# A change to a kernel

A Trainium2 kernel in raw Bass. Each change is traced through the code before it is run; then its result is given, and at the end why.

## The inputs

From the reference program:

~~~python
D_MODEL = 1024
BATCH = 1
SEQ = 1024
DEPTH = 1
DEC_BATCH = 8
DEC_SEQ = 8
PAST_LEN = 4096
PAGE_SIZE = 128
D_MIX = D_MODEL
D_ATTN = D_MIX // 2
D_CONV = D_MIX - D_ATTN
HEAD_DIM = 64
N_HEADS = D_ATTN // HEAD_DIM
N_IDX_HEADS = 8
IDX_DIM = 32
TOPK_MAX = 256
CONV_WIDTH = 3
D_FF = 4 * D_MODEL
N_BUCKETS = 32
MAX_DISTANCE = 128
Q_BLOCK = 128
EPS = 1e-6
ATTN_SCALE = HEAD_DIM ** -0.5
INDEX_SCALE = (IDX_DIM ** -0.5) * (N_IDX_HEADS ** -0.5)
SPLITS = (D_ATTN, D_ATTN, D_ATTN,
          N_IDX_HEADS * IDX_DIM, IDX_DIM,
          N_IDX_HEADS,
          D_CONV, D_CONV, D_CONV)
D_IN = sum(SPLITS)
kernel_name = "hymba_dsa_shortconv_decode_step"
_drawn_inputs = setup_inputs
def setup_inputs(seed: int = 0) -> dict:
    key = jax.random.key(seed)
    ks = jax.random.split(key, 20)
    n_pages = PAST_LEN // PAGE_SIZE
    in_use = DEC_BATCH * n_pages
    n_phys = in_use + max(1, in_use // 4)
    f32 = jnp.float32
    nrm = lambda k, shape, s=1.0: (jax.random.normal(k, shape, f32) * s)
    page_table = jax.random.permutation(ks[0], n_phys)[:in_use].reshape(DEC_BATCH, n_pages).astype(jnp.int32)
    return {
        "x_prompt": nrm(ks[1], (BATCH, SEQ, D_MODEL)),
        "x_sample": nrm(ks[2], (DEC_BATCH, DEC_SEQ, D_MODEL)),
        "cache_k": nrm(ks[3], (DEPTH, n_phys, PAGE_SIZE, N_HEADS, HEAD_DIM)),
        "cache_v": nrm(ks[4], (DEPTH, n_phys, PAGE_SIZE, N_HEADS, HEAD_DIM)),
        "cache_kidx": nrm(ks[5], (DEPTH, n_phys, PAGE_SIZE, IDX_DIM)),
        "state_conv": nrm(ks[6], (DEPTH, DEC_BATCH, CONV_WIDTH - 1, D_CONV)),
        "page_table": page_table,
        "rel_bias": nrm(ks[7], (N_BUCKETS, N_HEADS), 0.5),
        "g_mix": 1.0 + nrm(ks[8], (DEPTH, D_MODEL), 0.01),
        "w_in": nrm(ks[9], (DEPTH, D_MODEL, D_IN), D_MODEL ** -0.5),
        "conv_w": nrm(ks[10], (DEPTH, CONV_WIDTH, D_CONV), CONV_WIDTH ** -0.5),
        "w_out": nrm(ks[11], (DEPTH, D_MIX, D_MODEL), D_MIX ** -0.5),
        "g_mlp": 1.0 + nrm(ks[12], (DEPTH, D_MODEL), 0.01),
        "w_up": nrm(ks[13], (DEPTH, D_MODEL, D_FF), D_MODEL ** -0.5),
        "w_down": nrm(ks[14], (DEPTH, D_FF, D_MODEL), D_FF ** -0.5),
        "g_final": 1.0 + nrm(ks[15], (D_MODEL,), 0.01),
    }
def setup_inputs(seed=0):
    import zlib
    import numpy as np
    out = dict(_drawn_inputs(seed))
    spreads = {}
    factors = {}
    for name, (base, spread) in spreads.items():
        noise = np.random.default_rng([zlib.crc32(name.encode()), seed]).standard_normal(out[name].shape)
        drawn = base * np.exp(spread * noise) if base else spread * noise
        out[name] = __import__('jax').numpy.asarray(drawn.astype(out[name].dtype))
    for name, factor in factors.items():
        out[name] = (out[name] * factor).astype(out[name].dtype)
    return out
~~~

## The kernel

This version passes the check below. Parts that the changes do not touch are left out, as marked.

~~~python
from contextlib import ExitStack
import numpy as np
import concourse.bass as bass
from concourse import mybir
# ... lines 5 to 10 stand in the diff
U8 = mybir.dt.uint8
AX = mybir.AxisListType.X
ds = bass.ds
P = 128
D = 1024
KT = D // P
SEQ = 1024
NB = SEQ // P
DB, DS = 8, 8
SMP = DB * DS
TOK = SEQ + SMP
PAST, PAGE = 4096, 128
NPG = PAST // PAGE
NPAIR = NPG // 2
H, HD = 8, 64
IH, ID = 8, 32
DA = H * HD
# ... lines 28 to 36 left out
TILES = [(t * P, min(P, TOK - t * P)) for t in range((TOK + P - 1) // P)]
NT = len(TILES)
CH = [(0, 384), (384, 384), (768, TOK - 768)]
CW = 384
# ... lines 41 to 47 left out
SEGW = [(i + 1) * P for i in range(FIRST, NB)]
NEWC = 2 * NPG * P // 4
SEGW.append(NEWC + SMP)
NSEG = len(SEGW)
SEGO = [sum(SEGW[:s]) for s in range(NSEG)]
SMPSEG = NSEG - 1
SCW = sum(SEGW)
TIEBITS = 13
R_GMIX, R_GMLP, R_GFIN, R_CW, R_ST = 0, KT, 2 * KT, 3 * KT, 3 * KT + 3 * (DC // P)
NROWS = R_ST + DB * 2 * (DC // P)
K_ID, K_ONE, K_PAIR, K_M01, K_NF, K_CAUS, K_SQ = 0, 128, 256, 384, 448, 512, 768
KW = 776
def build_constants():
    import math
    r = np.arange(P)
# ... lines 63 to 73 left out
    seld = np.zeros((P, DB, P), np.uint16)
# ... lines 75 to 77 left out
    own_head = ((q[:, None] // DS) == (np.arange(DA)[None, :] // HD)) * one
# ... lines 79 to 97 left out
    col = np.arange(NEWC)
# ... lines 99 to 111 left out
UNITS = []
# ... lines 113 to 150 left out
def build(nc, a, outs):
    ctx = ExitStack()
    with ctx:
        def sem(name):
            return ctx.enter_context(nc.semaphore(name))
        arena = ctx.enter_context(nc.sbuf_tensor("arena", [P, 53200], F32))
        psum = ctx.enter_context(nc.psum_tensor("psum", [P, 8, 512], F32))
        btab = nc.dram_tensor("bias_scratch", [H, P, 383], F32).ap()
        wscr = nc.dram_tensor("wi_scratch", [SMP, IH], F32).ap()
        top = [0]
        def place(n, at=None):
            if at is None:
                at = top[0]
                top[0] += n
            return arena[:, at:at + n], at
        def v3(ap, **k):
            return ap.rearrange("p (a b) -> p a b", **k)
        xT_, XAT = place(KT * TOK)
        xT = v3(xT_, a=KT)
        nT_, NTAT = place(KT * TOK)
        nT = v3(nT_, a=KT)
        mixT_, MIXAT = place(KT * TOK)
        mixT = v3(mixT_, a=KT)
        const, _ = place(KW)
        ident = const[:, K_ID:K_ID + P]
        ones = const[:, K_ONE:K_ONE + P]
        pairsum = const[:, K_PAIR:K_PAIR + P]
        colsT, _ = place(NROWS)
        ints_, _ = place(64)
        ints = ints_.bitcast(I32)
        tieb, _ = place(16)
        sq_, SQAT = place(2 * CW)
        sq = v3(sq_, a=2)
        root, _ = place(CW)
        kiw_, _ = place(NT * NIDX)
        kiw = v3(kiw_, a=NT)
        wis_, _ = place(NT * IH)
        wis = v3(wis_, a=NT)
        bS_, _ = place(192)
        rbd, _ = place(8)
        rb31, _ = place(8)
        cnt2, _ = place(8)
        pgidx_, _ = place(2)
        pgidx = pgidx_.bitcast(I32)
        small, _ = place(64)
        eps = small[:, 0:1]
# ... lines 197 to 201 left out
        ptb_, _ = place(DB * NPG)
        ptb = ptb_.bitcast(I32)
        mm = small[:, 48:50]
        gm = small[:, 50:51]
        nmx = small[:, 52:56]
        rs8_, _ = place(16)
        rs8 = v3(rs8_, a=2)
        rinv8, _ = place(8)
        ulast_, _ = place(4 * 18)
        ulast = v3(ulast_, a=4)
        kT_, KTAT = place(4 * (TOK + 64))
        kT = v3(kT_, a=4)
        V_, VAT = place(NT * DA)
        V = v3(V_, a=NT)
        QIAT = top[0]
        qiT_, _ = place(2 * TOK)
        qiT = v3(qiT_, a=2)
        kiT4, _ = place(TOK)
        krow_, KRAT = place(2 * 512)
        krow = v3(krow_, a=2)
        kirep_, _ = place(2 * P, KRAT + 512)
        kirep = v3(kirep_, a=2)
        W0 = top[0]
        slab, _ = place(2 * KT * 512)
        slab = slab.rearrange("p (s k c) -> p s k c", s=2, k=KT)
        uw = 2 + SEQ + DB * (2 + DS)
# ... lines 228 to 233 stand in the diff
        ohp, _ = place(383, VAT + 1024)
        btsb, _ = place(383, VAT + 1408)
        ohs, _ = place(3072, KTAT)
        RQ_, _ = place(512, KTAT + 3072)
        RQ = RQ_.rearrange("p (q h r) -> p q h r", q=DS, h=H)
        kx, _ = place(4096, MIXAT)
        kiTc_, _ = place(4096, MIXAT + 4096)
        kiTc = v3(kiTc_, a=32)
        QiBD_, _ = place(2048, KTAT)
        QiBD = QiBD_.rearrange("p (b k h q) -> p b k h q", b=DB, k=4, h=IH)
        WB_, _ = place(1024, KTAT + 2048)
        WB = v3(WB_, a=DB)
        SEL_, _ = place(1024, KTAT + 3072)
        SEL = v3(SEL_, a=DB)
        wcol, _ = place(8, KTAT + 4096)
        relu_ = krow_
        relu = v3(relu_, a=2)
        urow_, _ = place(512, KRAT)
        SC, SCAT = place(SCW, XAT)
        seg = [SC[:, o:o + w] for o, w in zip(SEGO, SEGW)]
        junk = arena[:, XAT + SCW:XAT + SCW + 1584].bitcast(U8)
        eqb = arena[:, XAT + SCW + 1584:XAT + SCW + 2096].bitcast(BF16)
        assert SCW + 2096 <= KT * TOK
        RANK = arena[:, QIAT:QIAT + 1056].bitcast(U16)
        TZ = arena[:, QIAT + 1056:QIAT + 2112].bitcast(U16)
        cum = arena[:, QIAT + 2112:QIAT + 2624].bitcast(U16)
        TM = arena[:, QIAT:QIAT + 1056].bitcast(BF16)
        QB_, _ = place(2048, QIAT + 1056)
        QB = QB_.rearrange("p (b a c) -> p b a c", b=DB, a=4)
        pr_, _ = place(2048, W0)
        prob = v3(pr_, a=2)
        pT_, _ = place(2048, W0 + 2048)
        probT = pT_.rearrange("p (s k q) -> p s k q", s=2, k=NB)
        mnear_, _ = place(2048, W0 + 4096)
        mnear = mnear_.rearrange("p (h c) -> p h c", h=H)
        nbias_, _ = place(2048, W0 + 6144)
        nbias = nbias_.rearrange("p (h c) -> p h c", h=H)
        arow, _ = place(512, KRAT)
        rings = [place(4096, NTAT + 4096 * k)[0].rearrange("p (s k d) -> p s k d", s=4, k=2) for k in range(2)]
        kring, vring = rings
        KTb_, _ = place(2048, W0 + 8192)
        KTb = KTb_.rearrange("p (s a k) -> p s a k", s=4, a=4)
        LW = NPAIR * P + SMP
        L_, LAT = place(2 * LW, XAT + SEGO[SMPSEG])
        L = v3(L_, a=2)
        own_head_u = arena[:, LAT + 2 * LW:LAT + 2 * LW + DA // 2].bitcast(U16)
        own_head = arena[:, LAT + 2 * LW:LAT + 2 * LW + DA // 2].bitcast(BF16)
        assert SEGO[SMPSEG] + 2 * LW + DA // 2 <= KT * TOK
        seld_u = arena[:, KRAT + 512:KRAT + 1024].bitcast(U16)
        seld = v3(arena[:, KRAT + 512:KRAT + 1024].bitcast(BF16), a=DB)
        PTd_, _ = place(2 * 384, SQAT)
        PTd = v3(PTd_, a=2)
        od, _ = place(DA, NTAT + 8192)
        dst_, _ = place(32, SQAT + 768)
        dmax = v3(dst_[:, 0:18], a=2)
# ... lines 289 to 299 stand in the diff
        const_in, rows_in, ptab_in, pgidx_in = sem("const_in"), sem("rows_in"), sem("ptab_in"), sem("pgidx_in")
        rb_in, ohp_in, ohs_in, rows_turned = sem("rb_in"), sem("ohp_in"), sem("ohs_in"), sem("rows_turned")
        cols_ready, eps_set, x_turned, xt_dve = sem("cols_ready"), sem("eps_set"), sem("x_turned"), sem("xt_dve")
        xt_act, sq_ready, sq_used, root_ready = sem("xt_act"), sem("sq_ready"), sem("sq_used"), sem("root_ready")
        norm_ready, pj_ready, pj_act, pj_dve = sem("norm_ready"), sem("pj_ready"), sem("pj_act"), sem("pj_dve")
        kirep_ready, conv_done, v_ready, v_act = sem("kirep_ready"), sem("conv_done"), sem("v_ready"), sem("v_act")
        vst, kist, ust, dve_step = sem("vst"), sem("kist"), sem("ust"), sem("dve_step")
        act_step, wi_ready, wi_out, wi_in = sem("act_step"), sem("wi_ready"), sem("wi_out"), sem("wi_in")
        sel_in, ulast_ready, ulast_turned, urow_ready = sem("sel_in"), sem("ulast_ready"), sem("ulast_turned"), sem("urow_ready")
        ix_ready, ix_relu, ix_acc, causal_done = sem("ix_ready"), sem("ix_relu"), sem("ix_acc"), sem("causal_done")
        kx_in, kx_turned, kc_act, kc_dve = sem("kx_in"), sem("kx_turned"), sem("kc_act"), sem("kc_dve")
        wb_ready, qib_ready, si_ready, si_relu = sem("wb_ready"), sem("qib_ready"), sem("si_ready"), sem("si_relu")
        si_sum, sc_out, rank_in, sel_done = sem("si_sum"), sem("sc_out"), sem("rank_in"), sem("sel_done")
        rbd_ready, bt_ready = sem("rbd_ready"), sem("bt_ready")
        bt_sb, bt_out, nbias_in, bs_ready = sem("bt_sb"), sem("bt_out"), sem("nbias_in"), sem("bs_ready")
        bs_done, mnear_ready, lg_ready, lg_max = sem("bs_done"), sem("mnear_ready"), sem("lg_ready"), sem("lg_max")
        p_ready, pt_ready, pt_act, pt_dve = sem("p_ready"), sem("pt_ready"), sem("pt_act"), sem("pt_dve")
        pv_done, arow_ready, arow_turned, blk_done = sem("pv_done"), sem("arow_ready"), sem("arow_turned"), sem("blk_done")
        seld_in, pd_ready, pd_done, od_ready = sem("seld_in"), sem("pd_ready"), sem("pd_done"), sem("od_ready")
        rq_ready, mx_ready, kt_used = sem("rq_ready"), sem("mx_ready"), sem("kt_used")
        qb_ready, k_used, v_used, kt_ready = sem("qb_ready"), sem("k_used"), sem("v_used"), sem("kt_ready")
        kt_act, kt_dve, folded, l_done = sem("kt_act"), sem("kt_dve"), sem("folded"), sem("l_done")
        exp_done = sem("exp_done")
# ... lines 323 to 328 stand in the diff
        slab_in = [sem(f"slab_in{n}") for n in range(8)]
        kring_in = [sem(f"kring_in{s}") for s in range(4)]
        vring_in = [sem(f"vring_in{s}") for s in range(4)]
        kst = [sem("k_stored0"), sem("k_stored1")]
        yst = [sem("y_stored0"), sem("y_stored1")]
        block = ctx.enter_context(nc.Block())
        w_in_v = a["w_in"].rearrange("l (k p) c -> p (l k) c", p=P)
        w_up_v = a["w_up"].rearrange("l (k p) c -> p (l k) c", p=P)
        w_dn_v = a["w_down"].rearrange("l (f p) c -> p (l f) c", p=P)
# ... lines 338 to 359 left out
            ptc.append(tot)
            tot += 1 if n // H < 4 else 2
# ... lines 362 to 367 stand in the diff
                sp.dma_start(xrow[t][0:P, :], rows_of(xp, xs, t)).then_inc(x_in[t], 16)
            sp.dma_start(const, a["c_main"]).then_inc(const_in, 16)
# ... lines 370 to 375 left out
            for t in range(2, NT):
                sp.dma_start(xrow[t][0:TILES[t][1], :], rows_of(xp, xs, t)).then_inc(x_in[t], 16)
            sp.dma_start(ptb, a["page_table"].rearrange("b g -> (b g)").rearrange("(o n) -> o n", o=1)
                         .broadcast_to([P, DB * NPG])).then_inc(ptab_in, 16)
# ... lines 380 to 401 left out
            sp.dma_start(wscr, wis[0:SMP, NT - 1, :]).then_inc(wi_out, 16)
# ... lines 403 to 405 left out
            for k in range(2):
                for h in range(IH):
                    sp.dma_start(wcol[k * 64 + h * 8:k * 64 + h * 8 + 8, :],
                                 wscr[:, h].rearrange("(b q) -> q b", b=DB), allow_slow_non_contiguous=True).then_inc(wi_in, 16)
            sp.wait_ge(pj_ready, NFIRST)
            load_slab(2)
            sp.wait_ge(v_ready, NT)
            load_slab(3)
            sp.wait_ge(si_sum, 32)
            sp.dma_start(RANK, a["c_rank"]).then_inc(rank_in, 16)
# ... lines 416 to 421 left out
            sp.dma_start(own_head_u[0:SMP, :], a["c_bd"]).then_inc(seld_in, 16)
            sp.wait_ge(ust, 32)
            sp.dma_start(seld_u, a["c_seld"]).then_inc(seld_in, 16)
            sp.wait_ge(ptab_in, 48)
            def pages(i, src, ring, ring_in, used):
# ... lines 427 to 429 left out
                for s in range(4):
                    sp.wait_ge(used, i * 4 + s + 1)
                    for g in range(2):
                        sp.dma_start(ring[64 * g:64 * g + 64, s, :, :],
                                     src[ds(ids[2 * s + g], 1), :, :].rearrange("o r (k d) -> (o r) k d", k=2)).then_inc(ring_in[s], 16)
# ... lines 435 to 439 left out
            with sp.Fori(LGN // 2, NSTEP // 2) as i:
                pages(i - VLAG // 2, cv, vring, vring_in, v_used)
            sp.wait_ge(pv_done, LGN)
            sp.wait_ge(kt_used, NTILE)
            for t in range(NT):
# ... lines 445 to 455 stand in the diff
                sp.dma_start(rows_of(yp, ys, t), yrow[t % 2][0:TILES[t][1], :]).then_inc(yst[t % 2], 16)
            sp.wait_ge(yst[0], 16 * 5)
            sp.wait_ge(yst[1], 16 * 4)
        @block.gpsimd
        def _(pool):
# ... lines 461 to 464 left out
            pool.wait_ge(x_turned, 2 * NT)
            pool.indirect_dma_start(kx, None, cki, bass.IndirectOffsetOnAxis(ap=pgidx[:, 0:1], axis=0)).then_inc(kx_in, 16)
            pool.wait_ge(pj_act, UCNT[UPOS[("idx", NT - 1)]])
# ... lines 468 to 486 left out
            for i in range(NB):
                c0 = P if i == 0 else 0
                m = (const[:, K_CAUS + c0:K_CAUS + 2 * P] if i < FIRST
                     else seg[i - FIRST][:, (i - 1) * P:(i + 1) * P])
                for h in range(H):
# ... lines 492 to 497 stand in the diff
            pool.wait_ge(kst[1], 16 * 4)
# ... lines 499 to 515 stand in the diff
                               ACT.Copy).then_inc(xt_act, 1)
# ... lines 517 to 523 stand in the diff
                    return
                act.wait_ge(pj_ready, u + 1)
                b = bank(u % NPB)
                if kind == "idx":
# ... lines 528 to 560 left out
            for n in range(NIX):
# ... lines 562 to 565 left out
                act.activation(v, v, ACT.Relu).then_inc(ix_relu, 1)
# ... lines 567 to 572 left out
            for half in range(2):
# ... lines 574 to 578 left out
                for n in range(16 * half, 16 * half + 16):
# ... lines 580 to 582 left out
                    act.activation(relu[:, n % 2, :], bank(4 + n % 2), ACT.Relu).then_inc(si_relu, 1)
# ... lines 584 to 620 left out
            act.wait_ge(l_done, QKN[-1])
            for t, (o, w) in enumerate(TILES):
# ... lines 623 to 642 stand in the diff
                    act.wait_ge(yst[t % 2], 16 * (t // 2))
# ... lines 644 to 658 stand in the diff
            for t, (o, w) in enumerate(TILES):
                pe.wait_ge(x_in[t], 16)
# ... lines 661 to 668 left out
            pe.wait_ge(xt_dve, NT)
            pe.wait_ge(xt_act, NT)
            pe.transpose(bank(7)[:, 0:NROWS], prow, ident[0:NROWS, 0:NROWS]).then_inc(rows_turned, 1)
# ... lines 672 to 676 left out
            for t in range(3):
                out = bank(6)[64 * t:64 * t + 64, 0:P] if t < 2 else bank(6)[0:64, P:P + SMP]
                for q in range(DS):
                    o = (t * DS + q) * P
# ... lines 681 to 687 stand in the diff
                if u >= NPB and not NFIRST <= u < NFIRST + NPB:
                    pe.wait_ge(pj_act if UNITS[u - NPB][2] == "act" else pj_dve, UCNT[u - NPB])
                if u == 0:
                    pe.wait_ge(norm_ready, 3)
                    pe.wait_ge(bt_sb, 1)
                if kind == "idx":
# ... lines 694 to 713 left out
                else:
                    j, c = x
                    o, w = CH[c]
                    if kind == "qi":
                        s, col = 0, j * P
                    elif kind == "q":
                        s, col = 1, j * P
                        if x == (0, 0):
                            pe.wait_ge(slab_in[3], 16)
                    else:
                        s, col = j % 2, P * ("cg", "h", "bg").index(kind)
# ... lines 725 to 732 left out
            pe.wait_ge(pj_dve, UCNT[UPOS[("kit", NT - 1)]])
# ... lines 734 to 809 left out
            def k_logits(n, tt):
                m = 2 * n + tt
                b, c = m // NPAIR, tt * P
                bias = m % NPAIR == NPAIR - 1
# ... lines 814 to 936 left out
            for t, (o, w) in enumerate(TILES):
                pe.wait_ge(x2_in[t], 16)
                for g in range(2):
                    if t >= 4:
                        pe.wait_ge((x2_dve, x2_act)[g], t - 3)
                    for k in range(4):
                        i = pe.transpose(bank((2 * t + g) % 8)[:, k * P:k * P + w], xrow2[t][0:w, (4 * g + k) * P:(4 * g + k + 1) * P],
                                         ident[0:w, 0:w])
                    i.then_inc(x2_turned, 1)
            pe.wait_ge(x2_dve, NT)
# ... lines 947 to 988 stand in the diff
                    for k in range(4):
                        i = pe.transpose(bank((2 * t + g) % 8)[0:w, k * P:(k + 1) * P], nT[:, 4 * g + k, o:o + w], ident)
                    i.then_inc(y_turned, 1)
        @block.vector
        def _(dve):
            steps = [0, 0]
            def link(ins):
# ... lines 996 to 1010 stand in the diff
                dve.tensor_copy(xT[:, 0:4, o:o + w], bank((2 * t) % 8).rearrange("p (a b) -> p a b", a=4)[:, :, 0:w]).then_inc(xt_dve, 1)
            dve.wait_ge(rows_turned, 1)
            link(dve.tensor_copy(colsT, bank(7)[:, 0:NROWS]))
            dve.tensor_copy(mm[:, 0:1], colsT[:, 0:1]).then_inc(cols_ready, 1)
            dve.wait_ge(rb_in, 32)
            dve.tensor_tensor(rbd[0:NBUCK, :], rbd[0:NBUCK, :], rb31[0:NBUCK, :], ALU.subtract).then_inc(rbd_ready, 1)
# ... lines 1017 to 1022 left out
            i.then_inc(rq_ready, 1)
# ... lines 1024 to 1030 stand in the diff
                w = TILES[t][1]
                dve.wait_ge(pj_act, UCNT[UPOS[("idx", t)]])
# ... lines 1033 to 1036 left out
            def unit(u):
                kind, x, e = UNITS[u]
# ... lines 1039 to 1042 left out
                if kind == "h":
# ... lines 1044 to 1046 left out
                    if c < 2:
                        uu = ubuf[:, 2 + o:2 + o + w]
                        dve.tensor_tensor(uu, b[:, 0:w], uu, ALU.mult).then_inc(pj_dve, 1)
# ... lines 1050 to 1053 left out
                    dve.tensor_tensor(us, b[:, pw:w].rearrange("p (b t) -> p b t", b=DB), us, ALU.mult).then_inc(pj_dve, 1)
# ... lines 1055 to 1061 left out
                    for j in range(3):
# ... lines 1063 to 1069 left out
                        else:
                            dve.scalar_tensor_tensor(out=yp_, in0=ubuf[:, 2:2 + SEQ], scalar=cw, in1=yp_, op0=ALU.mult, op1=ALU.add)
                            dve.scalar_tensor_tensor(out=ys_, in0=usm[:, :, 2:10], scalar=cw, in1=ys_, op0=ALU.mult, op1=ALU.add).then_inc(conv_done, 1)
                            dve.wait_ge(conv_done, ch + 1)
                else:
                    dst = mixT[:, 4 + ch, o:o + w]
                    dve.tensor_tensor(dst, b[:, 0:w], dst, ALU.mult).then_inc(pj_dve, 1)
# ... lines 1077 to 1091 left out
            dve.tensor_scalar(wis[:, 0:NB, :], kiw[:, 0:NB, ID:NIDX], SCALE_I, None, ALU.mult).then_inc(dve_step, 1)
            dve.tensor_scalar(wis[0:SMP, NB, :], kiw[0:SMP, NB, ID:NIDX], SCALE_I, None, ALU.mult).then_inc(wi_ready, 1)
# ... lines 1094 to 1252 left out
            def block_row(i_):
# ... lines 1254 to 1258 left out
                dve.tensor_tensor(arow.rearrange("p (h d) -> p h d", h=H), bank(3).rearrange("p (h d) -> p h d", h=H),
                                  rinv8.rearrange("p (h o) -> p h o", o=1).broadcast_to([P, H, HD]), ALU.mult).then_inc(arow_ready, 1)
# ... lines 1261 to 1289 left out
            for n in range(NSTEP):
                if n in STEP_OUT:
                    b = STEP_OUT[n]
                    dve.wait_ge(v_used, NPAIR * (b + 1) + 4)
                    dve.scalar_tensor_tensor(out=od[0:SMP, :], in0=bank(7)[0:SMP, :], scalar=drs[0:SMP, b % 2:b % 2 + 1],
                                             in1=own_head[0:SMP, :], op0=ALU.mult, op1=ALU.mult).then_inc(od_ready, 1)
                if n in STEP_MAX:
# ... lines 1297 to 1301 left out
                    dve.tensor_scalar(dneg[:, b % 2:b % 2 + 1], dmx, -1.0, None, ALU.mult).then_inc(mx_ready, 1)
# ... lines 1303 to 1320 left out
                    block_cols(STEP_TURN[n])
            for t, (o, w) in enumerate(TILES):
# ... lines 1323 to 1340 stand in the diff
                    dve.wait_ge(yst[t % 2], 16 * (t // 2))
                dve.tensor_copy(yrow[t % 2][0:w, 0:512], bank((2 * t) % 8)[0:w, :]).then_inc(yr_dve, 1)
NAMES = ["x_prompt", "x_sample", "cache_k", "cache_v", "cache_kidx", "state_conv", "page_table", "rel_bias",
         "g_mix", "w_in", "conv_w", "w_out", "g_mlp", "w_up", "w_down", "g_final"]
OUTS = [(1, SEQ, D), (DB, DS, D), (1, 1, SEQ, H, HD), (1, 1, SEQ, H, HD), (1, 1, SEQ, ID), (1, 1, 2, DC),
        (1, DB, DS, H, HD), (1, DB, DS, H, HD), (1, DB, DS, ID), (1, DB, 2, DC)]
# ... lines 1347 to 1360 left out
~~~

## The check

Each version is built for the chip and then run in the instruction-level simulator with its race detector on. The run must end, and the outputs must be finite and agree with the reference within bounds. A version can fail by a data race, a semaphore race, a deadlock, NaN or inf, wrong values, a read of memory that it has not written, or a refusal by the build. The simulator fills memory that was never written with NaN and refuses most reads of bytes that still belong to an earlier tile. The race detector takes semaphore waits and drains, with what follows from them, as order. Queue order serves between TensorE's matmuls and transposes, except in the row-tile case below; on another engine it does not order a compute instruction's write after an earlier compute instruction's read, whatever the distance. It also counts as data races, when nothing orders them, two engines on one PSUM bank and 32-partition quadrant, reads included; two matmuls from different row tiles of one tiling mode into one bank and quadrant; and two Pool instructions in which different Q7 cores both read or both write the same 16 partitions, the cores being counted from each operand's start partition. A wait on an engine's compute instruction covers its earlier compute instructions. Most reads of SBUF or PSUM bytes last written under another tensor's name are refused, padding included.

## Change 1, to the kernel above

~~~diff
--- before.py
+++ after.py
@@ -5,6 +5,7 @@
 from concourse.alu_op_type import AluOpType as ALU
 ACT = mybir.ActivationFunctionType
 F32 = mybir.dt.float32
+F32R = mybir.dt.float32r
 I32 = mybir.dt.int32
 BF16 = mybir.dt.bfloat16
 U16 = mybir.dt.uint16
@@ -228,6 +229,7 @@
         ubuf, _ = place(uw)
         usm = ubuf[:, 2 + SEQ:uw].rearrange("p (b t) -> p b t", b=DB)
         top[0] = W0 + 10240
+        HR = (top[0] + 7) // 8 * 8 - 8 - 2 * CW
         assert top[0] <= 53200, top
         xrow = [arena[:, MIXAT + 1024 * t:MIXAT + 1024 * (t + 1)] for t in range(8)] + [V_[:, 0:1024]]
         prow = krow_[0:NROWS, 0:P]
@@ -289,11 +291,19 @@
         dmx, dsw, dneg, dsum, drs = dst_[:, 18:19], dst_[:, 19:20], dst_[:, 20:22], dst_[:, 22:24], dst_[:, 24:26]
         xrow2 = [arena[:, W0 + 1024 * t:W0 + 1024 * (t + 1)] for t in range(NT)]
         wout = v3(arena[:, KTAT:KTAT + 8192], a=KT)
-        wup = v3(arena[:, W0:W0 + 4096], a=KT)
-        wdn = v3(arena[:, W0 + 4096:W0 + 8192], a=4)
-        assert 8192 <= 4608 + 8 * DA
-        hT_, _ = place(4 * TOK, MIXAT)
-        hT = v3(hT_, a=4)
+        def split(name, n, hi_at, lo_at, a):
+            hi = nc.alloc_sbuf_tensor_at(name + "_hi", [P, n], F32R, offset=4 * hi_at).ap()
+            lo = nc.alloc_sbuf_tensor_at(name + "_lo", [P, n], F32R, offset=4 * lo_at).ap()
+            full = nc.alloc_sbuf_tensor_at(name + "_full", [P, n], F32, offset=4 * lo_at).ap()
+            return v3(hi, a=a), v3(lo, a=a), v3(full, a=a)
+        HW_ = 4 * CW
+        hrelu = v3(nc.alloc_sbuf_tensor_at("hrelu", [P, 2 * CW], F32, offset=4 * HR).ap(), a=2)
+        MB = (KTAT + 7) // 8 * 8
+        n_hi, n_lo, n_full = split("n", KT * TOK, MIXAT, NTAT, KT)
+        wd_hi, wd_lo, wd_full = split("wdn", 4096, MB, MB + 4096, 4)
+        h_hi, h_lo, h_full = split("h", 2 * HW_, MB + 8192, MB + 8192 + 2 * HW_, 2 * 4)
+        wu_hi, wu_lo, wu_full = split("wup", 4096, MB + 12288 + 4 * HW_, MB + 8192 + 4 * HW_, KT)
+        assert MB + 16384 + 4 * HW_ <= HR
         yrow = [arena[:, MIXAT + 1024 * s:MIXAT + 1024 * (s + 1)] for s in range(2)]
         def bank(b):
             return psum[:, b, :]
@@ -323,6 +333,8 @@
         wout_in, x2_turned, x2_dve, x2_act = sem("wout_in"), sem("x2_turned"), sem("x2_dve"), sem("x2_act")
         wup_in, wdn_in, wo_ready, wo_done = sem("wup_in"), sem("wdn_in"), sem("wo_ready"), sem("wo_done")
         up_ready, h_ready, dn_ready, y_done = sem("up_ready"), sem("h_ready"), sem("dn_ready"), sem("y_done")
+        wup_hi, wup_lo, wdn_hi, wdn_lo, h_act = sem("wup_hi"), sem("wup_lo"), sem("wdn_hi"), sem("wdn_lo"), sem("h_act")
+        pool_turns = sem("pool_turns")
         y_turned, up_relu, yr_act, yr_dve = sem("y_turned"), sem("up_relu"), sem("yr_act"), sem("yr_dve")
         x_in = [sem(f"x_in{t}") for t in range(NT)]
         x2_in = [sem(f"x2_in{t}") for t in range(NT)]
@@ -362,6 +374,11 @@
         pcount = [0]
         for n in range(LGN):
             pcount.append(pcount[-1] + (1 if n // H >= 4 else 0))
+        def stat_bank(r, c):
+            return c if r == 0 else 6 + c % 2
+        GROUP = [(kind, c, j) for kind, c in (("up", 0), ("up", 1), ("down", 0), ("up", 2), ("down", 1), ("down", 2))
+                 for j in range(4 if kind == "up" else KT)]
+        GCNT = [sum(x[0] == kind for x in GROUP[:u]) for u, (kind, _, _) in enumerate(GROUP)]
         @block.sync
         def _(sp):
             for t in range(2):
@@ -445,11 +462,14 @@
                 sp.dma_start(xrow2[t][0:TILES[t][1], :], rows_of(xp, xs, t)).then_inc(x2_in[t], 16)
             sp.dma_start(wout, w_out_v).then_inc(wout_in, 16)
             sp.wait_ge(x2_turned, 2 * NT)
-            with sp.Fori(0, 8) as g:
-                sp.wait_ge(up_ready, g * 12 + 1)
-                sp.dma_start(wup, w_up_v[:, :, ds(g * 512, 512)]).then_inc(wup_in, 16)
-                sp.wait_ge(dn_ready, g * 24 + 1)
-                sp.dma_start(wdn, w_dn_v[:, ds(g * 4, 4), :]).then_inc(wdn_in, 16)
+            sp.dma_start(wu_full, w_up_v[:, :, 0:512]).then_inc(wup_in, 16)
+            sp.wait_ge(wo_ready, 3 * KT)
+            sp.dma_start(wd_full, w_dn_v[:, 0:4, :]).then_inc(wdn_in, 16)
+            with sp.Fori(1, 8) as g:
+                sp.wait_ge(up_ready, g * 12)
+                sp.dma_start(wu_full, w_up_v[:, :, ds(g * 512, 512)]).then_inc(wup_in, 16)
+                sp.wait_ge(dn_ready, g * 24)
+                sp.dma_start(wd_full, w_dn_v[:, ds(g * 4, 4), :]).then_inc(wdn_in, 16)
             for t in range(NT):
                 sp.wait_ge(yr_act, t + 1)
                 sp.wait_ge(yr_dve, t + 1)
@@ -492,6 +512,19 @@
                     if i:
                         pool.wait_ge(lg_max, H * (i - 1) + h + 1)
                     pool.tensor_tensor(mnear[:, h, c0:2 * P], nbias[:, h, c0:2 * P], m, ALU.add).then_inc(mnear_ready, 1)
+            with pool.Fori(0, 8) as g:
+                pool.wait_ge(wup_in, g * 16 + 16)
+                pool.sem_inc(pool_turns, 1)
+                pool.tensor_copy(wu_hi, wu_full).then_inc(wup_hi, 1)
+                pool.wait_ge(wup_hi, g + 1)
+                pool.sem_inc(pool_turns, 1)
+                pool.tensor_tensor(wu_lo, wu_full, wu_hi, ALU.subtract).then_inc(wup_lo, 1)
+                pool.wait_ge(wdn_in, g * 16 + 16)
+                pool.sem_inc(pool_turns, 1)
+                pool.tensor_copy(wd_hi, wd_full).then_inc(wdn_hi, 1)
+                pool.wait_ge(wdn_hi, g + 1)
+                pool.sem_inc(pool_turns, 1)
+                pool.tensor_tensor(wd_lo, wd_full, wd_hi, ALU.subtract).then_inc(wdn_lo, 1)
             pool.wait_ge(kist, 16 * NT)
             pool.wait_ge(vst, 16 * NT)
             pool.wait_ge(kst[0], 16 * 5)
@@ -499,17 +532,17 @@
             pool.wait_ge(ust, 32)
         @block.scalar
         def _(act):
-            def rms(r):
-                for c, (o, w) in enumerate(CH):
-                    for k in range(KT):
-                        n = 24 * r + 8 * c + k
-                        if n >= 2:
-                            act.wait_ge(sq_used, n - 1)
-                        act.activation(sq[:, n % 2, 0:w], xT[:, k, o:o + w], ACT.Square).then_inc(sq_ready, 1)
-                    act.wait_ge(sq_used, 24 * r + 8 * c + 8)
-                    if 3 * r + c >= 1:
-                        act.wait_ge(norm_ready, 3 * r + c)
-                    act.activation(root[:, 0:w], psum[:, c, 0:w], ACT.Sqrt, bias=eps, scale=1.0 / D).then_inc(root_ready, 1)
+            def rms(r, c):
+                o, w = CH[c]
+                for k in range(KT):
+                    n = 24 * r + 8 * c + k
+                    if n >= 2:
+                        act.wait_ge(sq_used, n - 1)
+                    act.activation(sq[:, n % 2, 0:w], xT[:, k, o:o + w], ACT.Square).then_inc(sq_ready, 1)
+                act.wait_ge(sq_used, 24 * r + 8 * c + 8)
+                if 3 * r + c >= 1:
+                    act.wait_ge(norm_ready, 3 * r + c)
+                act.activation(root[:, 0:w], psum[:, stat_bank(r, c), 0:w], ACT.Sqrt, bias=eps, scale=1.0 / D).then_inc(root_ready, 1)
             for t, (o, w) in enumerate(TILES):
                 act.wait_ge(x_turned, 2 * t + 2)
                 act.activation(xT[:, 4:8, o:o + w], bank((2 * t + 1) % 8).rearrange("p (a b) -> p a b", a=4)[:, :, 0:w],
@@ -517,7 +550,8 @@
             act.wait_ge(xt_dve, NT)
             act.wait_ge(xt_act, NT)
             act.wait_ge(eps_set, 1)
-            rms(0)
+            for c in range(3):
+                rms(0, c)
             def unit(u):
                 kind, x, e = UNITS[u]
                 if e != "act":
@@ -623,20 +657,34 @@
                 act.wait_ge(x2_turned, 2 * t + 2)
                 act.activation(xT[:, 4:8, o:o + w], bank((2 * t + 1) % 8).rearrange("p (a b) -> p a b", a=4)[:, :, 0:w],
                                ACT.Copy).then_inc(x2_act, 1)
-            act.wait_ge(wo_done, 3 * KT)
-            rms(1)
-            with act.Fori(0, 8) as g:
-                for u in range(12):
-                    f, c = divmod(u, 3)
+            for c in range(3):
+                act.wait_ge(wo_done, KT * (c + 1))
+                rms(1, c)
+            def mlp(g):
+                for u, (kind, c, f) in enumerate(GROUP):
+                    if kind == "down":
+                        continue
                     o, w = CH[c]
-                    act.wait_ge(up_ready, g * 12 + u + 2)
-                    if u == 0:
-                        act.wait_ge(dn_ready, g * 24 + 1)
-                    act.activation(hT[:, f, o:o + w], bank(u % 6)[:, 0:w], ACT.Relu).then_inc(up_relu, 1)
-                    act.wait_ge(up_relu, g * 12 + u + 1)
-                    act.activation(hT[:, f, o:o + w], hT[:, f, o:o + w], ACT.Square).then_inc(h_ready, 1)
-            act.wait_ge(y_done, 8 * 24 + 1)
-            rms(2)
+                    i = GCNT[u]
+                    act.wait_ge(up_ready, g * 12 + i + 1)
+                    if not (isinstance(g, int) and g == 0 and i < 2):
+                        act.wait_ge(h_act, g * 12 + i - 1)
+                    act.activation(hrelu[:, i % 2, 0:w], bank(u % 6)[:, 0:w], ACT.Relu).then_inc(up_relu, 1)
+                    if f == 0 and c == 0 and not isinstance(g, int) or f == 0 and c == 0 and g:
+                        act.wait_ge(dn_ready, g * 24)
+                    if f == 0 and c == 2:
+                        act.wait_ge(dn_ready, g * 24 + KT)
+                    act.wait_ge(up_relu, g * 12 + i + 1)
+                    act.activation(h_full[:, 4 * (c % 2) + f, 0:w], hrelu[:, i % 2, 0:w], ACT.Square)
+                    act.activation(h_hi[:, 4 * (c % 2) + f, 0:w], hrelu[:, i % 2, 0:w], ACT.Square).then_inc(h_act, 1)
+            mlp(0)
+            with act.Fori(1, 7) as g:
+                mlp(g)
+            mlp(7)
+            act.wait_ge(h_act, 96)
+            for c in range(3):
+                act.wait_ge(y_done, 7 * 24 + KT * (c + 1))
+                rms(2, c)
             for t, (o, w) in enumerate(TILES):
                 act.wait_ge(y_turned, 2 * t + 2)
                 if t >= 2:
@@ -644,15 +692,14 @@
                 act.activation(yrow[t % 2][0:w, 512:1024], bank((2 * t + 1) % 8)[0:w, :], ACT.Copy).then_inc(yr_act, 1)
         @block.tensor
         def _(pe):
-            def rms(r):
-                for c, (o, w) in enumerate(CH):
-                    for k in range(KT):
-                        n = 24 * r + 8 * c + k
-                        pe.wait_ge(sq_ready, n + 1)
-                        i = pe.matmul(psum[:, c, 0:w], ones, sq[:, n % 2, 0:w], start=(k == 0), stop=(k == KT - 1))
-                        i.then_inc(sq_used, 1)
-            pe.sem_inc(up_ready, 1)
-            pe.sem_inc(dn_ready, 1)
+            def rms(r, c):
+                o, w = CH[c]
+                if r and c == 2:
+                    pe.wait_ge(root_ready, 3 * r + 1)
+                for k in range(KT):
+                    n = 24 * r + 8 * c + k
+                    pe.wait_ge(sq_ready, n + 1)
+                    pe.matmul(psum[:, stat_bank(r, c), 0:w], ones, sq[:, n % 2, 0:w], start=(k == 0), stop=(k == KT - 1)).then_inc(sq_used, 1)
             pe.sem_inc(k_used, 4)
             pe.sem_inc(v_used, 4)
             pe.wait_ge(const_in, 16)
@@ -681,7 +728,8 @@
                     i = pe.matmul(out, RQ_[0:NBUCK, q * 64:(q + 1) * 64], ohs[0:NBUCK, o:o + out.shape[1]],
                                   start=(q == 0), stop=(q == DS - 1), skip_group_check=True)
             i.then_inc(bs_ready, 1)
-            rms(0)
+            for c in range(3):
+                rms(0, c)
             def unit(u):
                 kind, x, e = UNITS[u]
                 b = bank(u % NPB)
@@ -947,42 +995,71 @@
             pe.wait_ge(x2_act, NT)
             pe.wait_ge(wout_in, 16)
             for u in range(3 * KT):
-                j, c = divmod(u, 3)
+                c, j = divmod(u, KT)
                 o, w = CH[c]
+                if u == 2 * KT:
+                    rms(1, 0)
                 if u >= 6:
                     pe.wait_ge(wo_done, u - 5)
                 for k in range(KT):
                     i = pe.matmul(bank(u % 6)[:, 0:w], wout[:, k, j * P:(j + 1) * P], mixT[:, k, o:o + w], start=(k == 0), stop=(k == KT - 1))
                 i.then_inc(wo_ready, 1)
-            pe.wait_ge(wo_done, 3 * KT)
-            rms(1)
-            pe.wait_ge(norm_ready, 6)
-            with pe.Fori(0, 8) as g:
-                pe.wait_ge(wup_in, g * 16 + 16)
-                for u in range(12):
-                    f, c = divmod(u, 3)
+            rms(1, 1)
+            def mlp(g):
+                first = isinstance(g, int) and g == 0
+                last = isinstance(g, int) and g == 7
+                pe.wait_ge(wup_lo, g + 1)
+                for u, (kind, c, j) in enumerate(GROUP):
                     o, w = CH[c]
+                    b = bank(u % 6)[:, 0:w]
+                    if j == 0 and kind == "up" and first:
+                        pe.wait_ge(norm_ready, 4 + c)
                     if u < 6:
-                        pe.wait_ge(y_done, g * 24 + 1)
+                        if first:
+                            pe.wait_ge(wo_done, 3 * KT - 5 + u)
+                        else:
+                            pe.wait_ge(y_done, g * 24 - 5 + u)
+                    elif GROUP[u - 6][0] == "up":
+                        pe.wait_ge(up_relu, g * 12 + GCNT[u - 6] + 1)
                     else:
-                        pe.wait_ge(up_relu, g * 12 + u - 5)
-                    for k in range(KT):
-                        i = pe.matmul(bank(u % 6)[:, 0:w], wup[:, k, f * P:(f + 1) * P], nT[:, k, o:o + w], start=(k == 0), stop=(k == KT - 1))
-                    i.then_inc(up_ready, 1)
-                pe.wait_ge(wdn_in, g * 16 + 16)
-                pe.wait_ge(h_ready, g * 12 + 12)
-                for u in range(24):
-                    j, c = divmod(u, 3)
-                    o, w = CH[c]
-                    if u >= 6:
-                        pe.wait_ge(y_done, g * 24 + u - 4)
-                    for f in range(4):
-                        i = pe.matmul(bank(u % 6)[:, 0:w], wdn[:, f, j * P:(j + 1) * P], hT[:, f, o:o + w], start=(f == 0), stop=(f == 3))
-                    i.then_inc(dn_ready, 1)
-            pe.wait_ge(y_done, 8 * 24 + 1)
-            rms(2)
-            pe.wait_ge(norm_ready, 9)
+                        pe.wait_ge(y_done, g * 24 + GCNT[u - 6] + 1)
+                    if kind == "up":
+                        col = slice(j * P, (j + 1) * P)
+                        for k in range(KT):
+                            pe.matmul(b, wu_hi[:, k, col], n_hi[:, k, o:o + w], start=(k == 0), stop=False)
+                            pe.matmul(b, wu_hi[:, k, col], n_lo[:, k, o:o + w], start=False, stop=False)
+                            i = pe.matmul(b, wu_lo[:, k, col], n_hi[:, k, o:o + w], start=False, stop=(k == KT - 1))
+                        i.then_inc(up_ready, 1)
+                    else:
+                        if j == 0:
+                            if c == 0:
+                                pe.wait_ge(wdn_lo, g + 1)
+                            pe.wait_ge(h_ready, g * 12 + 4 * (c + 1))
+                        col = slice(j * P, (j + 1) * P)
+                        for f in range(4):
+                            hf = 4 * (c % 2) + f
+                            pe.matmul(b, wd_hi[:, f, col], h_hi[:, hf, 0:w], start=(f == 0), stop=False)
+                            pe.matmul(b, wd_hi[:, f, col], h_lo[:, hf, 0:w], start=False, stop=False)
+                            i = pe.matmul(b, wd_lo[:, f, col], h_hi[:, hf, 0:w], start=False, stop=(f == 3))
+                        i.then_inc(dn_ready, 1)
+                    if first and u == 3:
+                        rms(1, 2)
+                    if last and (kind, c, j) == ("down", 1, KT - 1):
+                        rms(2, 0)
+                if last:
+                    rms(2, 1)
+                    rms(2, 2)
+            mlp(0)
+            with pe.Fori(1, 7) as g:
+                mlp(g)
+            mlp(7)
             for t, (o, w) in enumerate(TILES):
+                if t % 3 == 0:
+                    pe.wait_ge(norm_ready, 7 + t // 3)
+                if t == 0:
+                    pe.wait_ge(y_done, 8 * 24)
+                if t == 3:
+                    pe.wait_ge(root_ready, 9)
                 for g in range(2):
                     if t >= 4:
                         pe.wait_ge((yr_dve, yr_act)[g], t - 3)
@@ -996,15 +1073,18 @@
                 ins.then_inc(dve_step, 1)
                 steps[1] += 1
                 dve.wait_ge(dve_step, steps[0] + steps[1])
-            def rms(r):
-                for c, (o, w) in enumerate(CH):
-                    dve.wait_ge(root_ready, 3 * r + c + 1)
-                    link(dve.reciprocal(root[:, 0:w], root[:, 0:w]))
-                    for k in range(KT):
-                        i = dve.scalar_tensor_tensor(out=nT[:, k, o:o + w], in0=xT[:, k, o:o + w], scalar=colsT[:, r * KT + k:r * KT + k + 1],
-                                                     in1=root[:, 0:w], op0=ALU.mult, op1=ALU.mult)
-                    i.then_inc(norm_ready, 1)
-            dve.sem_inc(y_done, 1)
+            def rms(r, c):
+                o, w = CH[c]
+                dve.wait_ge(root_ready, 3 * r + c + 1)
+                link(dve.reciprocal(root[:, 0:w], root[:, 0:w]))
+                for k in range(KT):
+                    i = dve.scalar_tensor_tensor(out=nT[:, k, o:o + w], in0=xT[:, k, o:o + w], scalar=colsT[:, r * KT + k:r * KT + k + 1],
+                                                 in1=root[:, 0:w], op0=ALU.mult, op1=ALU.mult)
+                if r == 1:
+                    link(i)
+                    link(dve.tensor_copy(n_hi[:, :, o:o + w], n_full[:, :, o:o + w]))
+                    i = dve.tensor_tensor(n_lo[:, :, o:o + w], n_full[:, :, o:o + w], n_hi[:, :, o:o + w], ALU.subtract)
+                i.then_inc(norm_ready, 1)
             dve.memset(eps, EPS).then_inc(eps_set, 1)
             for t, (o, w) in enumerate(TILES):
                 dve.wait_ge(x_turned, 2 * t + 1)
@@ -1024,7 +1104,8 @@
             dve.wait_ge(bs_ready, 1)
             dve.tensor_copy(bS_[:, 0:P], bank(6)[:, 0:P])
             dve.tensor_copy(bS_[0:64, P:P + SMP], bank(6)[0:64, P:P + SMP]).then_inc(bs_done, 1)
-            rms(0)
+            for c in range(3):
+                rms(0, c)
             link(dve.memset(ubuf[:, 0:2], 0.0))
             stc = colsT[:, R_ST:NROWS].rearrange("p (b s c) -> p b s c", b=DB, s=2)
             def kirep_make(t):
@@ -1323,18 +1404,36 @@
                 dve.wait_ge(x2_turned, 2 * t + 1)
                 dve.tensor_copy(xT[:, 0:4, o:o + w], bank((2 * t) % 8).rearrange("p (a b) -> p a b", a=4)[:, :, 0:w]).then_inc(x2_dve, 1)
             for u in range(3 * KT):
-                j, c = divmod(u, 3)
+                c, j = divmod(u, KT)
                 o, w = CH[c]
                 dve.wait_ge(wo_ready, u + 1)
                 dve.tensor_tensor(xT[:, j, o:o + w], bank(u % 6)[:, 0:w], xT[:, j, o:o + w], ALU.add).then_inc(wo_done, 1)
-            rms(1)
-            with dve.Fori(0, 8) as g:
-                for u in range(24):
-                    j, c = divmod(u, 3)
+                if u == 2 * KT + 1:
+                    rms(1, 0)
+            rms(1, 1)
+            rms(1, 2)
+            def mlp(g):
+                for u, (kind, c, j) in enumerate(GROUP):
                     o, w = CH[c]
-                    dve.wait_ge(dn_ready, g * 24 + u + 2)
-                    dve.tensor_tensor(xT[:, j, o:o + w], bank(u % 6)[:, 0:w], xT[:, j, o:o + w], ALU.add).then_inc(y_done, 1)
-            rms(2)
+                    i = GCNT[u]
+                    if kind == "up":
+                        hf = 4 * (c % 2) + j
+                        dve.wait_ge(h_act, g * 12 + i + 1)
+                        dve.tensor_tensor(h_lo[:, hf, 0:w], h_full[:, hf, 0:w], h_hi[:, hf, 0:w], ALU.subtract).then_inc(h_ready, 1)
+                    else:
+                        dve.wait_ge(dn_ready, g * 24 + i + 1)
+                        if not isinstance(g, int) or g:
+                            dve.wait_ge(y_done, g * 24 + i - 23)
+                        dve.tensor_tensor(xT[:, j, o:o + w], bank(u % 6)[:, 0:w], xT[:, j, o:o + w], ALU.add).then_inc(y_done, 1)
+                    if isinstance(g, int) and g == 7 and (kind, c, j) == ("down", 2, 1):
+                        rms(2, 0)
+            dve.wait_ge(wo_done, 3 * KT)
+            mlp(0)
+            with dve.Fori(1, 7) as g:
+                mlp(g)
+            mlp(7)
+            rms(2, 1)
+            rms(2, 2)
             for t, (o, w) in enumerate(TILES):
                 dve.wait_ge(y_turned, 2 * t + 1)
                 if t >= 2:
~~~

### Trace

1. Hunks in order.
- F32R is named. `HR` is placed below the top.
- `split` makes hi/lo/full tensors for n, wdn, h and wup; `hrelu` is added. These are separate allocations over arena bytes.
- Semaphores `wup_hi` to `h_act`, `pool_turns`; tables `stat_bank`, `GROUP`, `GCNT`.
- SP: first wup and wdn loads hoisted, loop 1..7.
- Pool: hi/lo splits of both weights.
- ACT: `rms(r, c)`, per-chunk waits, `mlp(g)` with `hrelu`, `h_full`, `h_hi`.
- PE: statistic banks 6/7, chunk-major w_out, three-term matmuls, final transposes with new waits.
- DVE: `rms(r, c)` with an extra split for r=1, chunk-major adds, `h_lo`, `y_done` waits; the initial increments of `up_ready`, `dn_ready`, `y_done` are gone.

2. Space, in words. XAT=0, NTAT=8704, MIXAT=17408, const at 26112. Adding the printed places gives KTAT=29286 (lines 197 to 201 could add a little), VAT=33894, QIAT=38502, KRAT=41766, W0=42790, top=53030. `HR` = 53032-8-768 = 52256, ending at 53024. MB=29288. wd_hi is 29288..33384, wd_lo/full ..37480, h_hi ..40552, h_lo/full ..43624, wu_lo/full ..47720, wu_hi ..51816. The assert 51816 <= 52256 holds. In bytes the arena is 212800 per partition, unchanged. This closes, provided that arena starts at offset 0, which the choice of offsets presumes.

3. Are loads over old data ordered? `xrow2` spans 42790..52006. wu_full waits `x2_turned, 2 * NT`, after the last transpose. wd_full overlaps `wout` (29286..37478) and waits `wo_ready, 3 * KT`. hrelu lies above xrow2. h_hi covers V tiles 7 and 8 (37478..38502), which wout did not reach. Tile 7's PE reads precede wout through `pv_done`, tile 8's through SP's `v_used` waits. For the V stores no `vst` wait ahead of wout is among the printed lines, so that point stays undecided.

4. w_out and statistics. n_hi chunk 0 overwrites mixT columns 0..383. DVE does so after u=17 (`2 * KT + 1`); chunk 0 was read by units 0..7. Chunks 1 and 2 follow wo_ready 24. Bank 6 takes statistics for c=0, bank 7 for c=1, bank 6 again for c=2 behind `root_ready` 4. The transposes there were evacuated through x2_dve/x2_act. PE at u=16 waits squares of chunk 0, which need wo_done 8, reached by DVE. ACT then needs norm_ready 4 before root of chunk 1; DVE reaches rms(1,0) after unit 17, which PE issues without waiting for chunk 1. No cycle.

5. The MLP rotation. GROUP is up0 u0-3, up1 u4-7, down0 u8-15, up2 u16-19, down1 u20-27, down2 u28-35; 36 is a multiple of 6.
- g=0, u=0 waits wo_done 19: w_out unit 18 held bank 0.
- g=1, u=0 waits y_done 19: previous u=30 is down index 18, done at 19.
- u=8 waits up_relu for u=2: 3. u=14 waits y_done for u=8: 1.
- g=7, u=35 waits y_done for u=29: 168+17+1=186.
Each bank was read before its rewrite.

6. The h slots. ACT at c=0 waits dn_ready g*24, at c=2 dn_ready g*24+8, since chunk 2 reuses slots 0..3. Chunk 1 uses 4..7, covered by the g*24 wait. hrelu slot i%2 waits h_act g*12+i-1, the square of i-2; for g=0 the first two are skipped. PE waits h_ready 4, 8, 12 for down 0, 1, 2, and DVE makes them in GROUP order. PE's rms(1,2) at u=3 needs ACT's rms(1,2), which precedes ACT's mlp(0); up units 0..3 sit in banks 0..3 meanwhile. No deadlock.

7. Pool. The wu_full load of g waits up_ready g*12, so PE has finished both wu halves. The copy to wu_hi increments wup_hi, the subtraction waits it and increments wup_lo. The Trainium skill, in "GPSIMD Engine Reference", says a wait is needed where another core's partitions are read; here each operand starts at partition 0 and a wait exists too. SBUF only, so the engine is legal. wdn is symmetrical.

8. Tail. rms(2,0) on DVE comes after down(2,1) of g=7; PE issued its matmuls after down(1,7), and ACT needs y_done 176. Chunk 2's statistics reuse bank 6 behind root_ready 7. Final transposes t=0..2 use banks 0..5 after y_done 192; t=3 uses 6 and 7 after `root_ready, 9`. norm_ready 7, 8, 9 match three tiles per chunk. Closed.

9. Names: who writes each `full` tensor before its first read?
- wu_full: the SP load writes `wu_full`, Pool reads `wu_full`. Good.
- wd_full: likewise.
- h_full: ACT writes `h_full[...]`, DVE reads `h_full`. Good; h_lo is then written under its own name and read by PE.
- hrelu: written and read as hrelu.
- n_full: `split("n", KT * TOK, MIXAT, NTAT, KT)` allocates a tensor "n_full" at bytes 4*NTAT. The writer in `rms` is `dve.scalar_tensor_tensor(out=nT[:, k, o:o + w], ...)`, and nT is `place(KT * TOK)`, a slice of "arena". For r=1 the next instruction after `link(i)` is `dve.tensor_copy(n_hi[:, :, o:o + w], n_full[:, :, o:o + w])`.
Could something else write those bytes as n_full first? No printed line has n_full as output, and the nT write directly precedes the read. The `link` gives time order, not ownership. The bytes were last written under "arena" and are read under "n_full", which the check refuses.

10. Is nT perhaps a view of the same tensor, as bitcast views such as RANK are? Those come from `arena[...]`.bitcast and keep the arena name; n_full comes from `nc.alloc_sbuf_tensor_at(name + "_full", ...)` and is a separate tensor. The suspicion stands. The r=2 pass writes and reads nT under arena, so only r=1 is hit.

11. Operand rules: matmul operands are both F32R written as F32R by DVE, Pool or ACT; widths 384 and 320, one bank each. Nothing printed makes the build refuse them.

12. Weighing: bank and semaphore counts close. The possible `vst` overlap is undecided and depends on unseen lines. The n_full read occurs on every schedule, in DVE's first rms(1, 0), before any MLP matmul. The forecast is a refused read of bytes that still belong to another tensor.

Verdict before the run: it reads memory that it has not written, or goes out of bounds (chance of passing: 10 in 100).

### Result

The version read memory that it had not written, or went out of bounds.

~~~text
RuntimeError: Attempt to read data for sbuf tensor n_full_52 (id: 10) accessed memory that's potentially conflicting with
  - arena (line 157, 
~~~

## Trying a fix

Step 9 found this: the message's read of `n_full_52` (id: 10) is `rms(1, c)`'s split, and `arena` (line 157, then cut) owns bytes written through `nT`. The r == 1 products must be written as `n_full`; rounds 0 and 2 keep `nT`.

~~~diff
--- before.py
+++ after.py
@@ -1079,5 +1079,5 @@
                 link(dve.reciprocal(root[:, 0:w], root[:, 0:w]))
                 for k in range(KT):
-                    i = dve.scalar_tensor_tensor(out=nT[:, k, o:o + w], in0=xT[:, k, o:o + w], scalar=colsT[:, r * KT + k:r * KT + k + 1],
+                    i = dve.scalar_tensor_tensor(out=(n_full if r == 1 else nT)[:, k, o:o + w], in0=xT[:, k, o:o + w], scalar=colsT[:, r * KT + k:r * KT + k + 1],
                                                  in1=root[:, 0:w], op0=ALU.mult, op1=ALU.mult)
                 if r == 1:
~~~

The eight products cover exactly the columns that the split reads, now under one name, and `link(i)` orders them. Round 2 rewrites each chunk as `nT` before the final transposes read it. No count or wait changes. The weight and h splits already write their `full` tensors by name. What remains is a fault hidden behind this early stop, such as the V stores under `h_hi`, for which no earlier `vst` wait is printed; that weighs modestly. Chance of passing: 82 in 100.

The patched version failed with a data race.

~~~text
RaceCondition: Single-core race (core 0)
READ(arena) without proper synchronization with prior op WRITE(n_full_52) which is DVE instruction #1512, but this READ is only synchronized with DVE instructions through #1511.
Prior Instruction I-13459 : DVE TensorScalarPtr wait:S[dve_step]>=541 out=[dt.float32@n_full_52_set:[[8704, 128], [1, 384]]] in=[dt.float32@arena_set:[[53200, 128], [1, 384]], dt.float32@arena_set+26896:[[53200, 128], [1, 1]], dt.float32@arena_set+27836:[[53200, 128], [1, 384]]] op0=AluOpType.mult reverse0=False op1=AluOpType.mult reverse1=False apply_transpose=False is_tensor_scalar_addr=False is_scalar_tensor_tensor=True is_tensor_tensor_scan=False negate_second_output=False 
[cut]
~~~

### A second try, on top of the first

The first fault is gone; another shows. The message is cut before the reader. Write #1512 is round 1's `k=0` product, and a reader covered through #1511, the reciprocal, is likely a later product of that loop, reading `xT`. Byte 34816 of `n_full` misses `xT` only if `arena` starts at offset 0. The Trainium skill's "SBUF — State Buffer" gives 224 KiB with 16 KiB of scratch. With the scratch likely first, `n_full` starts at `arena` column 4608 or up to 48 lower, and `k=4` reads 4352..4736. The change's `4 * at` offsets set this off, in `split` and `hrelu` alike. Both families need one known base. 53200 columns leave at most 192 spare bytes, so base 16576 with 53152 columns lies inside the reservation; two arenas placed alike need no guessed start.

~~~diff
--- before.py
+++ after.py
@@ -155,5 +155,7 @@
         def sem(name):
             return ctx.enter_context(nc.semaphore(name))
-        arena = ctx.enter_context(nc.sbuf_tensor("arena", [P, 53200], F32))
+        ctx.enter_context(nc.sbuf_tensor("arena_room", [P, 53200], F32))
+        ABASE = 16384 + 192
+        arena = nc.alloc_sbuf_tensor_at("arena", [P, 53152], F32, offset=ABASE).ap()
         psum = ctx.enter_context(nc.psum_tensor("psum", [P, 8, 512], F32))
         btab = nc.dram_tensor("bias_scratch", [H, P, 383], F32).ap()
@@ -231,5 +233,5 @@
         top[0] = W0 + 10240
         HR = (top[0] + 7) // 8 * 8 - 8 - 2 * CW
-        assert top[0] <= 53200, top
+        assert top[0] <= 53152, top
         xrow = [arena[:, MIXAT + 1024 * t:MIXAT + 1024 * (t + 1)] for t in range(8)] + [V_[:, 0:1024]]
         prow = krow_[0:NROWS, 0:P]
@@ -293,10 +295,10 @@
         wout = v3(arena[:, KTAT:KTAT + 8192], a=KT)
         def split(name, n, hi_at, lo_at, a):
-            hi = nc.alloc_sbuf_tensor_at(name + "_hi", [P, n], F32R, offset=4 * hi_at).ap()
-            lo = nc.alloc_sbuf_tensor_at(name + "_lo", [P, n], F32R, offset=4 * lo_at).ap()
-            full = nc.alloc_sbuf_tensor_at(name + "_full", [P, n], F32, offset=4 * lo_at).ap()
+            hi = nc.alloc_sbuf_tensor_at(name + "_hi", [P, n], F32R, offset=ABASE + 4 * hi_at).ap()
+            lo = nc.alloc_sbuf_tensor_at(name + "_lo", [P, n], F32R, offset=ABASE + 4 * lo_at).ap()
+            full = nc.alloc_sbuf_tensor_at(name + "_full", [P, n], F32, offset=ABASE + 4 * lo_at).ap()
             return v3(hi, a=a), v3(lo, a=a), v3(full, a=a)
         HW_ = 4 * CW
-        hrelu = v3(nc.alloc_sbuf_tensor_at("hrelu", [P, 2 * CW], F32, offset=4 * HR).ap(), a=2)
+        hrelu = v3(nc.alloc_sbuf_tensor_at("hrelu", [P, 2 * CW], F32, offset=ABASE + 4 * HR).ap(), a=2)
         MB = (KTAT + 7) // 8 * 8
         n_hi, n_lo, n_full = split("n", KT * TOK, MIXAT, NTAT, KT)
~~~

With `arena` and the named tensors counted from 16576, `n_full` starts right behind `xT` and every planned overlap falls where the trace put it. The top of 53030 stays under 53152, and 16576 + 212608 = 229184 bytes is below 224 KiB. The risks are that the base is inferred from a cut message, that the allocator may treat the placed `arena` differently, and that a further race was hidden behind the wrong base. Chance of passing: 66 in 100.

The patched version passed the check.

The run confirms that one base for `arena` and the named tensors, with the products written as `n_full`, passes; it was not run on a chip. The patch cures both faults and adds no wait. It gives up 48 columns of `arena`. "need no guessed start" is false: `ABASE = 16384 + 192` still rests on inferred scratch placement. The new base without the product line was not tested.

## Why change 1 failed

Two rules decide the case. The first is the check's: most reads of SBUF or PSUM bytes last written under another tensor's name are refused. The wait in `link` gives order, not a name.

The second is that tensors meant to share bytes must take their offsets from one base. `split` and `hrelu` passed `offset=4 * ...` without the start of `arena`. The Trainium skill's page "SBUF — State Buffer" reserves 16 KiB for DMA scratch; with that in front, the named tensors lay 4096 to 4144 words too low inside `arena`. The race of the first try fits such a shift and does not fit base 0. `n_full` then covered part of `xT` and part of `nT`, and `wd_hi` covered `const`, `colsT` and `root`.

Before the change `nT`, `wup`, `wdn` and `hT` were all slices of `arena`, so neither a name nor a base could differ.

With the shifted base a chip would compute from wrong and overwritten bytes (not run). The name alone, at a right base, would trouble only the checker.

The trace in hindsight. The forecast before the first run was right, and step 9 decided it. Step 2 rests on a guess, "provided that arena starts at offset 0", which the first try's race speaks against. The overlaps in step 3 and "n_hi chunk 0 overwrites mixT columns 0..383" in step 4 inherit it: with a base of 16384 to 16576 bytes, `n_hi` begins at `arena` word 13312 or up to 48 lower. In step 9, "the nT write directly precedes the read" is true in time only: with that base the bytes read as `n_full` lay partly in `xT`, which `arena` also owned, so its verdict stands. Step 10 saw the separate name but not the shift. Its "only r=1 is hit" fails as well, since later reads of `xT` and `const` would meet bytes written as `n_lo` and `wd_hi`. The counts in steps 5, 6 and 8 hold. The `vst` doubt in step 3 rested on unprinted lines; the failing runs do not settle it, and the patched version drew no report.

To carry over. When a change lays tensors by absolute offset over an existing arena, check that both use the same base address, and that before each read the last write of those bytes went out under the name that is read.
